# A change to a kernel

A Trainium2 kernel in Tile. Each change is traced through the code before it is run; then its result is given, and at the end why.

## The inputs

From the reference program:

~~~python
D_MODEL = 1024
BATCH = 1
SEQ = 1024
DEPTH = 2
GRID_W = 64
CTX_LEN = 256
HEAD_DIM = 64
ATTN_HEADS = 8
ATTN_KV_HEADS = 2
ATTN_GROUP = ATTN_HEADS // ATTN_KV_HEADS
ATTN_WIDTH = ATTN_HEADS * HEAD_DIM
KV_WIDTH = ATTN_KV_HEADS * HEAD_DIM
ATTN_SCALE = HEAD_DIM ** -0.5
Q_BLOCK = 128
ROPE_THETA = 10000.0
HYENA_WIDTH = 256
HYENA_ORDER = 2
SHORT_CONV = 3
FILTER_BANDS = 16
FILTER_EMB = 1 + 2 * FILTER_BANDS
FILTER_HIDDEN = 64
HYENA_TARGET = 1e-2
HYENA_FAST_DECAY_PCT = 0.3
HYENA_SLOW_DECAY_PCT = 1.5
HYENA_MIN_DECAY = math.log(HYENA_TARGET) / HYENA_SLOW_DECAY_PCT
HYENA_MAX_DECAY = math.log(HYENA_TARGET) / HYENA_FAST_DECAY_PCT
GLA_HEADS = 4
GLA_DK = 32
GLA_DV = 64
GLA_K_WIDTH = GLA_HEADS * GLA_DK
GLA_V_WIDTH = GLA_HEADS * GLA_DV
GLA_GATE_RANK = 16
GLA_GATE_TAU = 16.0
GLA_CHUNK = 64
MIX_WIDTH = ATTN_WIDTH + HYENA_WIDTH + GLA_V_WIDTH
FFN_HIDDEN = -(-8 * D_MODEL // (3 * 256)) * 256
N_MOD = 6
NORM_EPS = 1e-6
IN_WIDTH = sum(IN_SPLITS)
~~~

The reference program's inputs, by name, type and shape:

~~~text
x: float32 [1, 1024, 1024]
c: float32 [1, 1024]
ctx: float32 [1, 256, 1024]
c_ctx: float32 [1024]
ada_w: float32 [2, 1024, 6144]
ada_b: float32 [2, 6144]
norm1_g: float32 [2, 1024]
w_in: float32 [2, 1024, 2336]
q_norm_g: float32 [2, 64]
k_norm_g: float32 [2, 64]
hy_conv_w: float32 [2, 3, 768]
hy_conv_b: float32 [2, 768]
filt_w1: float32 [2, 33, 64]
filt_b1: float32 [2, 64]
filt_w2: float32 [2, 64, 64]
filt_b2: float32 [2, 64]
filt_w3: float32 [2, 64, 1024]
filt_freq: float32 [2, 64]
hy_bias: float32 [2, 2, 256]
gla_gate_w: float32 [2, 2, 16, 128]
gla_gate_b: float32 [2, 2, 128]
out_norm_g: float32 [2, 1024]
w_out: float32 [2, 1024, 1024]
norm2_g: float32 [2, 1024]
ffn_w1: float32 [2, 1024, 2816]
ffn_w3: float32 [2, 1024, 2816]
ffn_w2: float32 [2, 2816, 1024]
final_norm_g: float32 [1024]
~~~

## The kernel

This version passes the check below. Parts that the changes do not touch are left out, as marked.

~~~python
import math
from contextlib import ExitStack
import numpy as np
import concourse.bass as bass
import concourse.tile as tile
from concourse import mybir
F32 = mybir.dt.float32
F32R = mybir.dt.float32r
BF16 = mybir.dt.bfloat16
U32 = mybir.dt.uint32
AF = mybir.ActivationFunctionType
ALU = mybir.AluOpType
AX = mybir.AxisListType
P = 128
D = 1024
KC = D // P
NLAT, NCTX = 1024, 256
NTOK = NLAT + NCTX
BLK = [(0, 512), (512, 512), (1024, 256)]
DEPTH = 2
HID = 2816
NHC = HID // P
EPS = 1e-6
TWO_PI = 2.0 * math.pi
MAGIC = 1.5 * 2.0 ** 23
C_Q, C_K, C_V, C_HY, C_GQ, C_GK, C_GV, C_GR, C_GF = 0, 512, 640, 768, 1536, 1664, 1792, 2048, 2304
R_ADAB, R_N1, R_N2, R_CW, R_CB, R_HB, R_GB, R_ON, R_END = 0, 48, 56, 64, 82, 88, 92, 94, 102
def _round12(a):
    b = np.asarray(a, np.float32).view(np.uint32).astype(np.uint64)
    b = (b + 0x7FF + ((b >> 12) & 1)) & ~np.uint64(0xFFF)
    return b.astype(np.uint32).view(np.float32)
def _hilo(m):
    m = np.asarray(m, np.float64)
    hi = _round12(m.astype(np.float32))
    lo = _round12((m - hi).astype(np.float32))
    return hi, lo
def _pk(m):
    t, k = m.shape
    return np.stack([x.reshape(t // P, P, k).transpose(1, 0, 2).reshape(P, -1) for x in _hilo(m)])
def _consts():
# ... lines 41 to 58 left out
    c["c_hb"] = hb.reshape(P, 256)
    def half(L):
        k, s = np.arange(L // 2), np.arange(L // 2)
        return np.cos(np.pi * (2 * k[None] + 1) * (2 * s[:, None] + 1) / (2 * L))
# ... lines 63 to 92 left out
OFF = {}
# ... lines 94 to 97 left out
DFT_W = _o
class Builder:
    def __init__(self, tc, A, out, dbg=None):
        self.tc, self.nc, self.A, self.out = tc, tc.nc, A, out
        self.dbg = dbg or {}
        self.uid = 0
        self.epoch = None
    def nm(self, s):
        self.uid += 1
        return f"{s}_{self.uid}"
    def dump(self, name, ap):
        if name in self.dbg:
            self.nc.sync.dma_start(out=self.dbg[name], in_=ap)
    def pool(self, name, bufs=1, **kw):
        return self.tc.tile_pool(name=self.nm(name), bufs=bufs, **kw)
    def t(self, pool, shape, dt, tag, bufs=None):
        kw = {} if bufs is None else {"bufs": bufs}
        return pool.tile(shape, dt, name=self.nm(tag), tag=tag, **kw)
    def ps(self, role=None):
        role = self.role if role is None else role
        if role is None:
            role = self.cyc[self.nps % len(self.cyc)]
            self.nps += 1
        return self.psum.tile([P, 512], F32, name=self.nm("ps"), tag=f"ps{role}", bufs=2)
    def act_table(self, name):
        if self.epoch is not None:
            self.epoch.__exit__(None, None, None)
        ins = self.nc.scalar.preload_act_table_set(name)
        self.tc.keep_in_program_order(ins)
        self.epoch = self.tc.issue_after(getattr(ins, "ins", ins))
        self.epoch.__enter__()
    def mm(self, out, w, x, start, stop):
        self.nc.tensor.matmul(out, w, x, start=start, stop=stop)
    def mm3(self, out, w, x, start, stop):
        self.mm(out, w[0], x[0], start, False)
        self.mm(out, w[0], x[1], False, False)
        self.mm(out, w[1], x[0], False, stop)
    def tr(self, out, in_, n=P):
        self.nc.tensor.transpose(out, in_, self.ident[:n, :n])
    def lo(self, eng, out, x, hi):
        eng.tensor_tensor(out=out, in0=x, in1=hi.bitcast(F32), op=ALU.subtract)
    def rsqrt(self, pool, v, n, tag, eps=None):
# ... lines 140 to 151 left out
    def setup(self, es):
        nc, tc, A = self.nc, self.tc, self.A
        self.role, self.nps, self.cyc = None, 0, (0, 1, 2, 3)
        self.psum = es.enter_context(tc.tile_pool(name="psum", bufs=8, space=bass.MemoryType.PSUM))
        self.const = es.enter_context(tc.tile_pool(name="const", bufs=1, side="right"))
        self.dram = es.enter_context(tc.tile_pool(name="dram", bufs=1, space=bass.MemoryType.DRAM))
# ... lines 158 to 162 left out
        self.sel = self.t(cp, [P, 2, 2], F32, "sel")
# ... lines 164 to 192 left out
        self.sp_d = [self.t(d, [2, 2, P, 9, 256], F32, f"sp_d{l}") for l in range(DEPTH)]
        self.spc_d = self.t(d, [2, 2, P, 3, 256], F32, "spc_d")
        self.f2_d = self.t(d, [2, 64, NTOK], F32, "f2_d")
    def vectors(self, vp):
        nc, A = self.nc, self.A
        for srcs in ((("c", None, 8), ("c_ctx", None, 8), ("filt_b1", None, 1), ("filt_b2", None, 1), ("filt_freq", None, 1),
# ... lines 199 to 202 left out
            at, r = {}, 0
            for n, dst, cnt in srcs:
                cnt *= 1 if dst is None else DEPTH
                ds = " ".join("abc"[:len(A[n].shape)])
                flat = A[n].rearrange(f"{ds} -> ({ds})") if len(A[n].shape) > 1 else A[n]
                nc.sync.dma_start(out=raw[r:r + cnt], in_=flat.rearrange("(c p) -> c p", p=P))
                at[n] = r
# ... lines 210 to 212 left out
            if "c" in at:
                nc.scalar.activation(self.silc.rearrange("p k w -> p w k"), ps[:, 0:16].rearrange("p (w k) -> p w k", w=2), AF.Silu)
                nc.vector.tensor_copy(self.fvec, ps[:, 16:19])
                nc.vector.tensor_scalar_mul(self.fng, ps[:, at["final_norm_g"]:at["final_norm_g"] + 8], -0.5)
            for n, dst, cnt in srcs:
                if dst is not None:
                    o = ps[:, at[n]:at[n] + 2 * cnt].rearrange("p (l c) -> p l c", l=2)
                    nc.vector.tensor_scalar_mul(self.vecs[:, :, dst:dst + cnt], o, -0.5 if n == "out_norm_g" else 1.0)
    def ada_mod(self, l, part, c0, rows, ps):
        nc = self.nc
        m0, n = c0 // P, rows.shape[1] // P
        for m in range(n):
            self.tr(ps[:, 2 * m:2 * m + 2], rows[:, m * P:(m + 1) * P], 2)
        r = R_ADAB + part * 8 + m0
        b = self.vec[l][:, r:r + n].unsqueeze(2).to_broadcast([P, n, 2])
        nc.vector.tensor_tensor(out=self.mod[l][:, part * 8 + m0:part * 8 + m0 + n, :],
                                in0=ps[:, :2 * n].rearrange("p (a b) -> p a b", b=2), in1=b, op=ALU.add)
    def ada_pe(self, l, part, wp):
        nc = self.nc
        ps = [self.ps(), self.ps()]
        for k in range(KC):
            raw = self.t(wp, [P, D], F32, "ada", 3)
            nc.sync.dma_start(out=raw, in_=self.A["ada_w"][l, k * P:(k + 1) * P, part * D:(part + 1) * D])
            for i in range(2):
                self.mm(ps[i][:2], self.silc[:, k, :], raw[:, i * 512:(i + 1) * 512], k == 0, k == KC - 1)
        for i in range(2):
            rows = self.t(wp, [2, 512], F32, "adar", 1)
            nc.scalar.copy(rows, ps[i][:2])
            self.ada_mod(l, part, i * 512, rows, ps[i])
    def ada_dve(self, l, part, half, wp):
        nc = self.nc
        acc = self.t(wp, [P, 2, 512], F32, "adaacc", 1)
        c0 = half * 512
        for k in range(KC):
            raw = self.t(wp, [P, 512], F32, "adv", 2)
            nc.sync.dma_start(out=raw, in_=self.A["ada_w"][l, k * P:(k + 1) * P, part * D + c0:part * D + c0 + 512])
            for w in range(2):
                s = self.silc[:, k, w:w + 1]
                if k == 0:
                    nc.vector.tensor_scalar(out=acc[:, w], in0=raw, scalar1=s, scalar2=None, op0=ALU.mult)
                else:
                    nc.vector.scalar_tensor_tensor(out=acc[:, w], in0=raw, scalar=s, in1=acc[:, w], op0=ALU.mult, op1=ALU.add)
        ps = self.ps()
        for w in range(2):
            self.mm(ps[:2], self.sel[:, w], acc[:, w], w == 0, w == 1)
        rows = self.t(wp, [2, 512], F32, "adar", 1)
        nc.scalar.copy(rows, ps[:2])
        self.ada_mod(l, part, c0, rows, ps)
    def norm_scale(self, l, which):
        nc = self.nc
        sc = self.mod[l][:, (1 if which == 1 else 4) * 8:(1 if which == 1 else 4) * 8 + 8, :]
        g = self.vec[l][:, (R_N1 if which == 1 else R_N2):(R_N1 if which == 1 else R_N2) + 8]
        a = self.t(self.const, [P, 8, 2], F32, f"nsc{l}{which}")
        nc.vector.tensor_scalar(out=a, in0=sc, scalar1=-0.5, scalar2=-0.5, op0=ALU.mult, op1=ALU.add)
        nc.vector.tensor_tensor(out=a, in0=a, in1=g.unsqueeze(2).to_broadcast([P, 8, 2]), op=ALU.mult)
        return a
    def inv_rms(self, h, n, tp):
        nc = self.nc
        acc = self.t(tp, [P, 512], F32, "nacc", 1)[:, :n]
        for k in range(KC):
            if k == 0:
                nc.scalar.activation(acc, h[:, k, :], AF.Square)
            else:
                sq = self.t(tp, [P, 512], F32, "nsq", 2)[:, :n]
                nc.scalar.activation(sq, h[:, k, :], AF.Square)
                nc.vector.tensor_tensor(out=acc, in0=acc, in1=sq, op=ALU.add)
        ps = self.ps()[:, :n]
        self.mm(ps, self.onesd, acc, True, True)
        return self.rsqrt(tp, ps, n, "nr", EPS)
    def norm_u(self, h, u, n, scale, shift, tp):
        nc = self.nc
        r = self.inv_rms(h, n, tp)
        for k in range(KC):
            x = self.t(tp, [P, 512], F32, "nx", 2)[:, :n]
            nc.vector.scalar_tensor_tensor(out=x, in0=h[:, k, :], scalar=scale[:, k:k + 1], in1=r, op0=ALU.mult, op1=ALU.mult)
            nc.scalar.activation(u[:, 0, k, :], x, AF.Identity, bias=shift[:, k:k + 1])
            nc.vector.scalar_tensor_tensor(out=u[:, 1, k, :], in0=x, scalar=shift[:, k:k + 1], in1=u[:, 0, k, :].bitcast(F32),
                                           op0=ALU.add, op1=ALU.subtract)
    def load_w(self, wp, src, n, lo_eng=None, bufs=None):
        nc = self.nc
        raw = self.t(wp, [P, KC, P], F32, "raw")
        nc.sync.dma_start(out=raw[:, :, :n], in_=src.rearrange("(k p) c -> p k c", p=P))
        hl = self.t(wp, [P, 2, KC, P], F32R, "hl", bufs)
        self.split(raw[:, :, :n], hl[:, 0, :, :n], hl[:, 1, :, :n], lo_eng)
        return hl
    def split(self, raw, hi, lo, lo_eng=None):
        self.nc.scalar.copy(hi, raw)
        self.lo(lo_eng or self.nc.gpsimd, lo, raw, hi)
    def load_h(self, hp, xp):
        nc, A = self.nc, self.A
        self.h = [self.t(hp, [P, KC, n], F32, f"h{b}") for b, (o, n) in enumerate(BLK)]
        def load(tci):
            src = A["x"][0, tci * P:(tci + 1) * P] if tci < 8 else A["ctx"][0, (tci - 8) * P:(tci - 7) * P]
            x = self.t(xp, [P, D], F32, "x", 3)
            nc.sync.dma_start(out=x, in_=src)
            return x
        xs = [load(tci) for tci in range(3)]
        yield
        for tci in range(10):
            x = xs.pop(0) if xs else load(tci)
            b, o = min(tci // 4, 2), (tci % 4) * P
            for g in range(2):
                ps = self.ps()
                for k in range(4):
                    self.tr(ps[:, k * P:(k + 1) * P], x[:, (4 * g + k) * P:(4 * g + k + 1) * P])
                nc.scalar.copy(self.h[b][:, 4 * g:4 * g + 4, o:o + P], ps.rearrange("p (k t) -> p k t", t=P))
    def sin_arg(self, pool, ps, b, fr, n):
        nc = self.nc
# ... lines 321 to 328 left out
        for c in (c1, c2, c3):
            nc.vector.scalar_tensor_tensor(out=a, in0=k, scalar=-c, in1=a, op0=ALU.mult, op1=ALU.add)
        nc.vector.tensor_scalar(out=a, in0=a, scalar1=3.1415925, scalar2=-3.1415925, op0=ALU.min, op1=ALU.max)
        o = self.t(pool, [P, 512], F32, "nr", 2)[:, :n]
        nc.scalar.activation(o, a, AF.Sin)
        return o
    def filter_mlp(self, fp, tp):
        nc, A = self.nc, self.A
        w1 = self.t(fp, [33, P], F32, "fw1")
        w2 = self.t(fp, [P, P], F32, "fw2")
        zs = self.t(fp, [33, NTOK], F32, "fz")
        vb = self.fvec
        nc.gpsimd.memset(w2, 0.0)
# ... lines 342 to 347 left out
        for o, m in BLK:
            z = zs[:, o:o + m]
            ps = self.ps()[:, :m]
            self.mm(ps, w1, z, True, True)
            h1 = self.sin_arg(tp, ps, vb[:, 0:1], vb[:, 2:3], m)
            ps = self.ps()[:, :m]
            self.mm(ps, w2, h1, True, True)
            h2 = self.sin_arg(tp, ps, vb[:, 1:2], vb[:, 2:3], m)
            nc.sync.dma_start(out=self.f2_d.rearrange("l p t -> (l p) t")[:, o:o + m], in_=h2)
    def load_dft(self, hp):
        dft = self.t(hp, [P, 2, DFT_W], F32R, "dft", 1)
        for s in range(2):
            self.nc.gpsimd.dma_start(out=dft[:, s], in_=self.A["c_dft"][s])
        return dft
    def filter_body(self, l, kind, fp, dft):
        nc, A = self.nc, self.A
        lat = kind == "l"
        self.nsg = {512: 3, 256: 4, "my": 5}
        n, t0 = (NLAT, 0) if lat else (NCTX, NLAT)
        dst = self.sp_d[l] if lat else self.spc_d
        def pg():
            return self.t(fp, [P, 1024], F32, "pg", 5)
        X1 = self.t(fp, [P, NLAT], F32R, "X1", 1)
        X2 = self.t(fp, [64, NLAT], F32R, "X2", 1)
        raw = pg()
        for i in range(2):
            nc.sync.dma_start(out=raw[64 * i:64 * i + 64, :n], in_=self.f2_d[l][:, t0:t0 + n])
        nc.scalar.copy(X1[:, :n], raw[:, :n])
        self.lo(nc.vector, X2[:, :n], raw[0:64, :n], X1[0:64, :n])
        yield
        for order in range(2):
            W1 = self.t(fp, [P, 512], F32R, "W1", 1)
            wr = self.t(fp, [P, 512], F32, "sg512", self.nsg[512])
            for i in range(2):
                nc.sync.dma_start(out=wr[64 * i:64 * i + 64], in_=A["filt_w3"][l][:, order * 512:order * 512 + 512])
            nc.scalar.copy(W1, wr)
            self.lo(nc.vector, W1[64:P], wr[64:P], W1[64:P])
            for hf in range(2):
                win = pg()
                nc.sync.dma_start(out=win[:, :n], in_=A["c_w" + kind].rearrange("p (a t) -> p a t", a=2)[:, hf])
                hs = []
                for pn in range(2):
                    c0 = pn * 256 + hf * P
                    h = pg()
                    for o in range(0, n, 512):
                        m = min(512, n - o)
                        ps = self.ps()[:, :m]
                        self.mm(ps, W1[:, c0:c0 + P], X1[:, o:o + m], True, False)
                        self.mm(ps, W1[0:64, c0:c0 + P], X2[:, o:o + m], False, True)
                        nc.vector.tensor_tensor(out=h[:, o:o + m], in0=ps, in1=win[:, o:o + m], op=ALU.mult)
                    hs.append(h)
                hp, hn = hs
                hd, hc = pg()[:, :n], pg()[:, :n]
                rev = hn[:, :n][:, ::-1][:, 0:n - 1]
                nc.scalar.copy(hd[:, 0:1], hp[:, 0:1])
                nc.scalar.copy(hc[:, 0:1], hp[:, 0:1])
                nc.vector.tensor_tensor(out=hd[:, 1:n], in0=hp[:, 1:n], in1=rev, op=ALU.subtract)
                nc.gpsimd.tensor_tensor(out=hc[:, 1:n], in0=hp[:, 1:n], in1=rev, op=ALU.add)
                s, q = hc, 0
                for L, cyc in [(L, False) for L in (1024, 512, 256) if L <= n] + [(256, True)]:
                    if cyc:
                        d = s
                    elif L == n:
                        d = hd
                    else:
                        d, s = self.halves(s, L, fp)
                    nk = L // 256
                    sp = self.t(fp, [P, 4, 256], F32, "spo", 1)
                    r = self.rot[:, 14:19] if cyc else None
                    for k, ps in enumerate(self.forward(d, L, cyc, dft, fp)):
                        pv = ps.rearrange("p (a c) -> p a c", a=2)
                        t = self.t(fp, [P, 2, P], F32, "t1", 2)
                        if cyc:
                            cc, ss = r[:, 0:1], r[:, 1:2]
                            t4 = self.t(fp, [P, P], F32, "t4", 1)
                            nc.scalar.activation(t4, pv[:, 1], AF.Copy, scale=r[:, 4:5])
                            nc.vector.scalar_tensor_tensor(out=sp[:, 1, 0:P], in0=pv[:, 0], scalar=r[:, 3:4], in1=t4,
                                                           op0=ALU.mult, op1=ALU.add)
                            cs = r[:, 2:3]
# ... lines 427 to 430 left out
                        nc.scalar.activation(t, pv[:, ::-1], AF.Copy, scale=ss)
                        nc.vector.scalar_tensor_tensor(out=sp[:, k, 0:P], in0=pv[:, 0], scalar=cc, in1=t[:, 0],
                                                       op0=ALU.mult, op1=ALU.add)
                        nc.vector.scalar_tensor_tensor(out=sp[:, k, P:256], in0=pv[:, 1], scalar=cs, in1=t[:, 1],
                                                       op0=ALU.mult, op1=ALU.subtract)
                    out = dst[order, hf]
                    nc.sync.dma_start(out=out[:, q:q + nk], in_=sp[:, :nk])
                    if cyc:
                        nc.sync.dma_start(out=out[:, q + 1, 0:P], in_=sp[:, 1, 0:P])
                    q += nk
                yield
    def start(self, hp, sp, tp):
        x = self.load_h(hp, sp)
        next(x)
        mlp = self.filter_mlp(sp, tp)
        next(mlp)
        self.vectors(sp)
        for _ in mlp:
            pass
        self.act_table("natural_log_exp_and_others")
        for _ in x:
            pass
        self.ada_pe(0, 1, sp)
        for i in range(2):
            self.ada_dve(0, 0, i, sp)
    def phase1(self, l):
        nc, A = self.nc, self.A
        last = l == DEPTH - 1
        W = A["w_in"][l]
        with ExitStack() as es:
            u = []
            up = es.enter_context(self.pool("u", reuse_waits="tile"))
            wc = self.pool("w1a", 2, side="right" if l == 0 else "left", reuse_waits="tile")
            wp = wc.__enter__()
            if l == 0:
                hp = self.hpool.__enter__()
            with ExitStack() as st:
# ... lines 468 to 473 left out
                for b, (o, n) in enumerate(BLK):
                    w = 0 if b < 2 else 1
                    u.append(self.t(up, [P, 2, KC, n], F32R, f"u{b}"))
                    self.norm_u(self.h[b], u[b], n, a[:, :, w], self.mod[l][:, 0:8, w], tp)
                    if not (last and b == 2):
                        for k in range(KC):
                            nc.sync.dma_start(out=self.h_d[k][:, o:o + n], in_=self.h[b][:, k, :])
            self.hpool.__exit__(None, None, None)
            if l == 0:
                fc = self.pool("filt", reuse_waits="tile")
                fp = fc.__enter__()
                self.cyc = (0, 1)
                dft = self.load_dft(fp)
                for kind in "lc":
                    for _ in self.filter_body(0, kind, fp, dft):
                        pass
                self.cyc = (2, 3)
            tpc = self.pool("t1", 2, side="right" if l == 0 else "left", reuse_waits="tile")
            tp = tpc.__enter__()
            def fm(wp, c0, blocks, evict, n=P):
                hl = self.load_w(wp, W[:, c0:c0 + n], n)
                for b in blocks:
                    ps = self.ps()[:n, :BLK[b][1]]
                    for k in range(KC):
                        self.mm3(ps, (hl[:, 0, k, :n], hl[:, 1, k, :n]), (u[b][:, 0, k, :], u[b][:, 1, k, :]), k == 0, k == KC - 1)
                    evict(b, ps)
            allb = [0, 1, 2]
            latb = [0, 1] if last else allb
            v = self.vec[l]
            for m in range(6):
                x = self.t(tp, [P, NTOK + 4], F32, "cx")
                for c in (0, NLAT + 1, NLAT + 2, NTOK + 3):
                    nc.vector.memset(x[:, c:c + 1], 0.0)
                pos = [1, 513, NLAT + 3]
                def ev(b, ps, x=x):
                    nc.scalar.copy(x[:, pos[b]:pos[b] + BLK[b][1]], ps)
                fm(wp, C_HY + m * P, latb, ev)
                y = self.t(tp, [P, NTOK], F32, "cy", 1)
                for s0, d0, n in ((0, 0, NLAT), (NLAT + 2, NLAT, NCTX))[:1 if last else 2]:
                    yy = y[:, d0:d0 + n]
                    nc.vector.tensor_scalar(out=yy, in0=x[:, s0:s0 + n], scalar1=v[:, R_CW + m:R_CW + m + 1],
# ... lines 515 to 525 left out
            self.kvp = self.pool("kvp", 1, side="right", reuse_waits="tile")
            kvp = self.kvp.__enter__()
            self.kraw = self.t(kvp, [P, 10, P], F32, "kraw")
            self.vraw = self.t(kvp, [P, 10, P], F32, "vraw")
            self.gsc = self.t(kvp, [P, 2, 3, 10], F32, "gsc")
            wp = es.enter_context(self.pool("w1", 2, reuse_waits="tile"))
            with self.pool("t1g", 2, reuse_waits="tile") as tp:
                self.gla_prep(l, last, W, wp, tp, fm, u, allb, latb)
            with self.pool("t1q", 2, reuse_waits="tile") as tp, self.pool("adaw", 1, reuse_waits="tile") as awp:
                if l == 0:
                    for i in range(2):
                        self.ada_dve(0, 2, i, awp)
                self.qkv(l, last, W, wp, tp, u)
    def load_tm(self, wp, srcs):
        nc = self.nc
        hl = self.t(wp, [P, 2, KC, 288], F32R, "tm")
        o = 0
        for s in srcs:
            n = s.shape[1]
            for c in range(0, n, P):
                m = min(P, n - c)
                raw = self.t(wp, [P, KC, P], F32, "raw")
                nc.sync.dma_start(out=raw[:, :, :m], in_=s[:, c:c + m].rearrange("(k p) c -> p k c", p=P))
                self.split(raw[:, :, :m], hl[:, 0, :, o:o + m], hl[:, 1, :, o:o + m])
                o += m
        return hl, o
    def tm(self, u, hl, n, tci):
        b, o = min(tci // 4, 2), (tci % 4) * P
        ps = self.ps()[:, :n]
        for k in range(KC):
            x = (u[b][:, 0, k, o:o + P], u[b][:, 1, k, o:o + P])
            self.mm(ps, x[0], hl[:, 0, k, :n], k == 0, False)
            self.mm(ps, x[0], hl[:, 1, k, :n], False, False)
            self.mm(ps, x[1], hl[:, 0, k, :n], False, k == KC - 1)
        return ps
    def log_sigmoid(self, tp, out, ps, n, b=None):
        nc = self.nc
        e = self.t(tp, [P, 512], F32, "ge")[:, :n]
        nc.scalar.activation(e, ps, AF.Abs, bias=0.0 if b is None else b)
        nc.scalar.activation(e, e, AF.Exp, scale=-1.0)
        nc.scalar.activation(e, e, AF.Ln, bias=1.0)
        if b is None:
            nc.vector.scalar_tensor_tensor(out=out, in0=ps, scalar=0.0, in1=e, op0=ALU.min, op1=ALU.subtract)
        else:
            m = self.t(tp, [P, 512], F32, "gm")[:, :n]
            nc.vector.tensor_scalar(out=m, in0=ps, scalar1=b, scalar2=0.0, op0=ALU.add, op1=ALU.min)
            nc.vector.tensor_tensor(out=out, in0=m, in1=e, op=ALU.subtract)
    def gla_prep(self, l, last, W, wp, tp, fm, u, allb, latb):
# ... lines 574 to 577 left out
        for tci in range(10):
            ps = self.tm(u, hl, n, tci)
            g = self.t(tp, [P, 256], F32, "gv")
            nc.scalar.copy(g, ps[:, :256])
            nc.sync.dma_start(out=self.gv_d[:, tci], in_=g)
            nc.vector.tensor_copy(lrt[:, tci], ps[:, 256:288])
# ... lines 584 to 597 left out
        def evq(b, ps):
            nc.scalar.activation(q[:, BLK[b][0]:BLK[b][0] + BLK[b][1]], ps, AF.Copy, scale=32.0 ** -0.5)
        def evk(b, ps):
            nc.scalar.copy(k[:, BLK[b][0]:BLK[b][0] + BLK[b][1]], ps)
# ... lines 602 to 604 left out
            def evr(b, ps, m=m):
                o, n = BLK[b]
                g = self.t(tp, [P, 512], F32, "gr")[:, :n]
                self.log_sigmoid(tp, g, ps, n)
                nc.scalar.activation(g, g, AF.Exp)
                nc.vector.tensor_tensor(out=g, in0=ps, in1=g, op=ALU.mult)
                nc.sync.dma_start(out=self.gr_d[m][:, o:o + n], in_=g)
# ... lines 612 to 616 left out
        for d in range(2):
            la = self.t(tp, [P, NTOK], F32, "t5", 3)
            for o, n in BLK:
                ps = self.ps()[:, :n]
                self.mm(ps, gw[:, d], lr[:, o:o + n], True, True)
                self.log_sigmoid(tp, la[:, o:o + n], ps, n, v[:, R_GB + d:R_GB + d + 1])
            G = self.t(tp, [P, NTOK], F32, "t5", 3)
            if d == 0:
                nc.vector.tensor_tensor_scan(out=G, data0=rst[:, 0:NTOK], data1=la, initial=0.0, op0=ALU.mult, op1=ALU.add)
            else:
                nc.vector.tensor_tensor_scan(out=G[:, ::-1], data0=rst[:, 1:NTOK + 1][:, ::-1], data1=la[:, ::-1], initial=0.0,
                                             op0=ALU.mult, op1=ALU.add)
            G3 = G.rearrange("p (c t) -> p c t", t=P)
# ... lines 630 to 638 left out
            nc.vector.tensor_copy(cc, c[:, :, 0])
            nc.vector.tensor_tensor(out=G3, in0=G3, in1=cc.unsqueeze(2).to_broadcast([P, 10, P]), op=ALU.subtract)
            E = self.t(tp, [P, NTOK], F32, "t5", 3)
            nc.scalar.activation(E, G, AF.Exp, scale=1.0 / 16)
            nc.scalar.activation(G, G, AF.Exp, scale=-1.0 / 16)
            nc.gpsimd.tensor_tensor(out=E, in0=E, in1=q, op=ALU.mult)
            nc.gpsimd.tensor_tensor(out=G, in0=G, in1=k, op=ALU.mult)
            nc.sync.dma_start(out=self.gq_d[d], in_=E)
            nc.sync.dma_start(out=self.gk_d[d], in_=G)
    def qkv(self, l, last, W, wp, tp, u):
        nc, A = self.nc, self.A
        rope = self.t(tp, [P, 8, 2, 64], F32, "rope", 1)
        nc.sync.dma_start(out=rope, in_=A["c_rope"].rearrange("p (c s f) -> p c s f", c=8, s=2))
        tabs = []
        for nm in ("q_norm_g", "k_norm_g"):
            g = self.t(tp, [P, 64], F32, "g" + nm, 1)
            nc.sync.dma_start(out=g, in_=A[nm][l].unsqueeze(0).to_broadcast([P, 64]))
            tb = self.t(tp, [P, 2, 8, 64], F32, "tab" + nm, 1)
            nc.vector.tensor_tensor(out=tb[:, 0], in0=rope[:, :, 0], in1=g.unsqueeze(1).to_broadcast([P, 8, 64]), op=ALU.mult)
            gs = g.rearrange("p (h f) -> p h f", h=2)[:, ::-1, :].unsqueeze(1).to_broadcast([P, 8, 2, 32])
            nc.vector.tensor_tensor(out=tb[:, 1].rearrange("p c (h f) -> p c h f", h=2),
                                    in0=rope[:, :, 1].rearrange("p c (h f) -> p c h f", h=2), in1=gs, op=ALU.mult)
            tabs.append((g, tb))
        mh = self.t(tp, [P, 1], F32, "mh", 1)
        nc.vector.memset(mh, -0.5)
        def heads(ps, nh, which, tci, out, scale):
            g, tb = tabs[which]
            n = nh * 64
            p3 = ps.rearrange("p (h f) -> p h f", f=64)
            sq = self.t(tp, [P, 256], F32, "hsq")[:, :n]
            nc.scalar.activation(sq, ps, AF.Square)
            ss = self.t(tp, [P, 4], F32, "hss")[:, :nh]
            nc.vector.tensor_reduce(out=ss, in_=sq.rearrange("p (h f) -> p h f", f=64), op=ALU.add, axis=AX.X)
            k = 1.0 / scale ** 2
            nc.vector.tensor_scalar(out=ss, in0=ss, scalar1=k / 64, scalar2=EPS * k, op0=ALU.mult, op1=ALU.add)
            nc.gpsimd.tensor_tensor(out=ss, in0=ss, in1=mh.to_broadcast([P, nh]), op=ALU.pow)
            x = self.t(tp, [P, 256], F32, "hx")[:, :n].rearrange("p (h f) -> p h f", f=64)
            nc.vector.tensor_tensor(out=x, in0=p3, in1=ss.unsqueeze(2).to_broadcast([P, nh, 64]), op=ALU.mult)
            if tci >= 8:
                nc.vector.tensor_tensor(out=out, in0=x, in1=g.unsqueeze(1).to_broadcast([P, nh, 64]), op=ALU.mult)
                return
            y = self.t(tp, [P, 256], F32, "hy")[:, :n].rearrange("p (h f) -> p h f", f=64)
            sw = x.rearrange("p h (s f) -> p h s f", s=2)[:, :, ::-1, :]
            nc.gpsimd.tensor_tensor(out=y.rearrange("p h (s f) -> p h s f", s=2), in0=sw,
                                    in1=tb[:, 1, tci].rearrange("p (s f) -> p s f", s=2).unsqueeze(1).to_broadcast([P, nh, 2, 32]),
                                    op=ALU.mult)
            nc.vector.tensor_tensor(out=x, in0=x, in1=tb[:, 0, tci].unsqueeze(1).to_broadcast([P, nh, 64]), op=ALU.mult)
            nc.vector.tensor_tensor(out=out, in0=x, in1=y, op=ALU.add)
        hl, n = self.load_tm(wp, [W[:, C_K:C_K + 256]])
        for tci in range(10):
            ps = self.tm(u, hl, n, tci)
            nc.scalar.copy(self.vraw[:, tci], ps[:, P:2 * P])
            heads(ps[:, :P], 2, 1, tci, self.kraw[:, tci].rearrange("p (h f) -> p h f", f=64), 1.0)
        for half in range(2):
            hl, n = self.load_tm(wp, [W[:, C_Q + half * 256:C_Q + half * 256 + 256]])
            for tci in range(8 if last else 10):
                ps = self.tm(u, hl, n, tci)
                o = self.t(tp, [P, 4, 64], F32, "ho")
                heads(ps, 4, 0, tci, o, 0.125)
                for h in range(4):
                    nc.sync.dma_start(out=self.q_d[half * 4 + h][:, tci], in_=o[:, h])
    def headnorm(self, tp, o, chunk, b0, n, l, v=None, gate=None):
        nc = self.nc
        if v is None:
            sq = self.t(tp, [P, 512], F32, "hn")[:, :n]
            nc.scalar.activation(sq, o, AF.Square)
            v = self.ps()[:, :n]
            self.mm(v, self.blk, sq, True, True)
            r = self.rsqrt(tp, v, n, "hr", EPS)
        else:
# ... lines 709 to 714 left out
    def attn_kv(self, ap, kvh):
        nc = self.nc
        K1 = self.t(ap, [P, NTOK], F32R, "K1")
        K2 = self.t(ap, [65, NTOK], F32R, "K2")
        kd = self.t(ap, [P, 10, 2, 64], F32, "kd", 1)
        src = self.kraw[:, :, kvh * 64:kvh * 64 + 64]
# ... lines 721 to 723 left out
        for b, (o, n) in enumerate(BLK):
# ... lines 725 to 727 left out
            hi = self.t(ap, [P, 512], F32, "khi", 1)[:, :n]
            nc.scalar.copy(K1[:, o:o + n], ps)
            nc.scalar.copy(K2[0:64, o:o + n], ps[0:64])
            nc.vector.tensor_copy(hi[64:P], K1[64:P, o:o + n].bitcast(F32))
            nc.vector.tensor_tensor(out=K1[64:P, o:o + n], in0=ps[64:P], in1=hi[64:P], op=ALU.subtract)
        V = []
        for j in range(2):
            t = self.t(ap, [P, 10, P], F32, f"V{j}")
            nc.scalar.copy(t[:, :, 64 * j:64 * j + 64], self.vraw[:, :, kvh * 64:kvh * 64 + 64])
            nc.gpsimd.memset(t[:, :, 64 - 64 * j:P - 64 * j], 1.0)
            V.append(t)
        return K1, K2, V
    def attn_q(self, last, ap, h, ops, b):
# ... lines 741 to 743 left out
        nt, c0 = n // P, o // P
# ... lines 745 to 749 left out
        Z = self.zt[self.nz % 3]
        self.nz += 1
        mx = self.t(ap, [P, 4, 3], F32, "mx", 2)
        ps = self.ps(0)[:, :n]
# ... lines 754 to 764 left out
        ps = self.ps(0)[:, :n]
# ... lines 766 to 769 left out
    def attn_o(self, ap, h, ops, b, Q, ot, v):
# ... lines 771 to 775 left out
        X = self.ps(2)[:, :n]
# ... lines 777 to 788 left out
    def attention(self, l, last, ap, np_):
# ... lines 790 to 795 left out
        for kvh in range(2):
            ops = self.attn_kv(ap, kvh)
            yield
            for pr in range(2):
                for b in blks:
# ... lines 801 to 803 left out
                    Q = [self.attn_q(last, ap, h0 + j, ops, b) for j in range(2)]
# ... lines 805 to 808 left out
                    yield
    def hyena(self, l, last, hp, np_, dft):
        nc = self.nc
        self.nsg = {512: 5, 256: 6, "my": 8}
        jobs = [("l", NLAT, 0)] + ([] if last else [("c", NCTX, NLAT)])
        for kind, n, t0 in jobs:
# ... lines 815 to 823 left out
    def sig(self, hp, L):
        if L == 1024:
            return self.t(hp, [P, 1024], F32, "pg", 5)
        return self.t(hp, [P, L], F32, f"sg{L}", self.nsg[L])
    def halves(self, s, L, hp):
        nc = self.nc
        d, c = self.sig(hp, L), self.sig(hp, L)
        nc.vector.tensor_tensor(out=d, in0=s[:, 0:L], in1=s[:, L:2 * L], op=ALU.subtract)
        nc.gpsimd.tensor_tensor(out=c, in0=s[:, 0:L], in1=s[:, L:2 * L], op=ALU.add)
        return d, c
    def mat(self, dft, nm, i, c0, w, cols):
        o = OFF[nm] + i * w + c0
        return dft[:, 0, o:o + cols], dft[:, 1, o:o + cols]
    def forward(self, d, L, cyc, dft, hp):
        nc = self.nc
        h = L // 2
# ... lines 840 to 856 left out
        for k in range(nk):
# ... lines 858 to 865 left out
            yield ps
    def hyena_conv(self, l, kind, n, t0, order, hf, z, dft, hp):
        nc = self.nc
        spec = (self.sp_d[l] if kind == "l" else self.spc_d)[order, hf]
# ... lines 870 to 932 left out
    def gla(self, l, last, gp, np_):
# ... lines 934 to 947 left out
        for d in range(2):
            order = [8, 9] + list(range(8)) if d == 0 else [9, 8] + list(range(7, -1, -1))
            S = None
            for i, c in enumerate(order):
# ... lines 952 to 963 left out
                if S is None:
                    S = kv
                else:
# ... lines 967 to 969 left out
                    S = S2
# ... lines 971 to 1014 left out
    def phase2(self, l):
        last = l == DEPTH - 1
        with ExitStack() as es:
            ap = es.enter_context(self.pool("attn", reuse_waits="tile"))
            np_ = es.enter_context(self.pool("hn", 2, reuse_waits="tile"))
            dp = self.pool("dft", 1, reuse_waits="tile")
            dft = self.load_dft(dp.__enter__())
            at = self.attention(l, last, ap, np_)
            def step(g):
                self.role = 3
                r = next(g, "end")
                self.role = None
                return r
            step(at)
            with self.pool("hy", 1, reuse_waits="tile") as hp:
                hy = self.hyena(l, last, hp, np_, dft)
                done = False
                while not done:
                    step(at)
                    done = step(hy) == "end"
            if not last:
                with self.pool("filt", 1, reuse_waits="tile") as fp:
                    f = self.filter_body(l + 1, "l", fp, dft)
                    step(f)
                    done = False
                    while not done:
                        step(at)
                        done = step(f) == "end"
            dp.__exit__(None, None, None)
            with self.pool("gla", 1, reuse_waits="tile") as gp:
                gl = self.gla(l, last, gp, np_)
                while True:
                    a = step(at)
                    g = step(gl)
                    if a == "end" and g == "end":
                        break
        self.kvp.__exit__(None, None, None)
    def phase3(self, l):
        nc, A = self.nc, self.A
        last = l == DEPTH - 1
        blks = [0, 1] if last else [0, 1, 2]
        self.hpool = self.pool("h", 1, side="right")
        hp = self.hpool.__enter__()
# ... lines 1058 to 1062 left out
        with ExitStack() as es:
# ... lines 1064 to 1066 left out
            ws = []
            for m in range(8):
                raw = self.t(wp, [P, KC, P], F32, "raw")
                nc.sync.dma_start(out=raw, in_=A["w_out"][l][:, m * P:(m + 1) * P].rearrange("(k p) c -> p k c", p=P))
                hl = self.t(wo, [P, 2, KC, P], F32R, "wo")
                self.split(raw, hl[:, 0], hl[:, 1])
                ws.append(hl)
            if l == 0:
                awp = es.enter_context(self.pool("adaw", 1))
                for part in (3, 4, 5):
                    for i in range(2):
                        self.ada_dve(0, part, i, awp)
            for b in blks:
                o, n = BLK[b]
                w = 0 if b < 2 else 1
                ys = []
                for k in range(KC):
                    raw = self.t(yp, [P, 512], F32, "yr", 3)[:, :n]
                    nc.sync.dma_start(out=raw, in_=self.y_d[k][:, o:o + n])
                    y = self.t(yp, [P, 2, 512], F32R, "y", 10)
                    self.split(raw, y[:, 0, :n], y[:, 1, :n], nc.vector)
                    ys.append(y)
                for m in range(8):
                    ps = self.ps()[:, :n]
                    for k in range(KC):
                        self.mm3(ps, (ws[m][:, 0, k], ws[m][:, 1, k]), (ys[k][:, 0, :n], ys[k][:, 1, :n]), k == 0, k == KC - 1)
                    h = self.h[b][:, m, :]
                    nc.vector.scalar_tensor_tensor(out=h, in0=ps, scalar=self.mod[l][:, 16 + m, w:w + 1], in1=h,
                                                   op0=ALU.mult, op1=ALU.add)
    def phase4(self, l):
        nc, A = self.nc, self.A
        last = l == DEPTH - 1
        blks = [0, 1] if last else [0, 1, 2]
        with ExitStack() as es:
            up = es.enter_context(self.pool("u2"))
            u = {b: self.t(up, [P, 2, KC, BLK[b][1]], F32R, f"u{b}") for b in blks}
            a = self.norm_scale(l, 2)
            with self.pool("n2", 2) as tp:
                for b in blks:
                    w = 0 if b < 2 else 1
                    self.norm_u(self.h[b], u[b], BLK[b][1], a[:, :, w], self.mod[l][:, 24:32, w], tp)
            self.act_table("silu_and_others")
            wp = es.enter_context(self.pool("w4", 2, reuse_waits="tile"))
            gp = es.enter_context(self.pool("g", 2, reuse_waits="tile"))
            nt = NLAT if last else NTOK
            ada = [] if last else [(p, i) for p in range(6) for i in range(2)]
            awp = None if last else es.enter_context(self.pool("adaw", 1, reuse_waits="tile"))
            for m0 in range(0, NHC, 2):
                gs, w2s = [], []
                for m in range(m0, m0 + 2):
                    c = slice(m * P, (m + 1) * P)
                    g = self.t(gp, [P, 2, nt], F32R, "g")
                    w1 = self.load_w(wp, A["ffn_w1"][l][:, c], P, bufs=3)
                    w3 = self.load_w(wp, A["ffn_w3"][l][:, c], P, bufs=3)
                    raw = self.t(wp, [P, KC, P], F32, "raw")
                    nc.sync.dma_start(out=raw.rearrange("p a b -> p (a b)"), in_=A["ffn_w2"][l][c, :])
                    w2 = self.t(wp, [P, 2, KC, P], F32R, "w2")
                    self.split(raw, w2[:, 0], w2[:, 1])
                    for b in blks:
                        o, n = BLK[b]
                        p1, p3 = self.ps()[:, :n], self.ps()[:, :n]
                        for ps, wt in ((p1, w1), (p3, w3)):
                            for k in range(KC):
                                self.mm3(ps, (wt[:, 0, k], wt[:, 1, k]), (u[b][:, 0, k], u[b][:, 1, k]), k == 0, k == KC - 1)
                        s = self.t(gp, [P, 512], F32, "s", 2)[:, :n]
                        nc.scalar.activation(s, p1, AF.Silu)
                        nc.vector.tensor_tensor(out=s, in0=p3, in1=s, op=ALU.mult)
                        nc.scalar.copy(g[:, 0, o:o + n], s)
                        self.lo(nc.vector, g[:, 1, o:o + n], s, g[:, 0, o:o + n])
                    gs.append(g)
                    w2s.append(w2)
                for b in blks:
                    o, n = BLK[b]
                    w = 0 if b < 2 else 1
                    for k in range(KC):
                        ps = self.ps()[:, :n]
                        for i in range(2):
                            self.mm3(ps, (w2s[i][:, 0, k], w2s[i][:, 1, k]), (gs[i][:, 0, o:o + n], gs[i][:, 1, o:o + n]),
                                     i == 0, i == 1)
                        h = self.h[b][:, k, :]
                        nc.vector.scalar_tensor_tensor(out=h, in0=ps, scalar=self.mod[l][:, 40 + k, w:w + 1], in1=h,
                                                       op0=ALU.mult, op1=ALU.add)
                for _ in range(2 if m0 == 0 else 1):
                    if ada:
                        self.ada_dve(l + 1, *ada.pop(0), awp)
    def finish(self):
        nc = self.nc
        with self.pool("fin", 2) as tp:
            for b in range(2):
                o, n = BLK[b]
                r = self.inv_rms(self.h[b], n, tp)
                for k in range(KC):
                    h = self.h[b][:, k, :]
                    nc.vector.scalar_tensor_tensor(out=h, in0=h, scalar=self.fng[:, k:k + 1], in1=r, op0=ALU.mult, op1=ALU.mult)
                for j in range(n // P):
                    ot = self.t(tp, [P, D], F32, "ot")
                    for g in range(2):
                        ps = self.ps()
                        for k in range(4):
                            self.tr(ps[:, k * P:(k + 1) * P], self.h[b][:, 4 * g + k, j * P:(j + 1) * P])
                        nc.scalar.copy(ot[:, g * 512:(g + 1) * 512], ps)
                    nc.sync.dma_start(out=self.out[0, o + j * P:o + (j + 1) * P], in_=ot)
        self.hpool.__exit__(None, None, None)
    def build(self):
        with ExitStack() as es:
# ... lines 1172 to 1179 left out
            self.act_table("natural_log_exp_and_others")
            self.finish()
            self.epoch.__exit__(None, None, None)
_INS = ["x", "c", "ctx", "c_ctx", "ada_w", "ada_b", "norm1_g", "w_in", "q_norm_g", "k_norm_g", "hy_conv_w", "hy_conv_b",
        "filt_w1", "filt_b1", "filt_w2", "filt_b2", "filt_w3", "filt_freq", "hy_bias", "gla_gate_w", "gla_gate_b",
        "out_norm_g", "w_out", "norm2_g", "ffn_w1", "ffn_w3", "ffn_w2", "final_norm_g"]
def kernel(**inputs):
    import concourse.bacc as bacc
    from concourse.bass_utils import run_bass_kernel_spmd
    nc = bacc.Bacc("TRN2", target_bir_lowering=False, num_devices=1)
    arrays, A = {}, {}
    data = {n: np.ascontiguousarray(inputs[n]) for n in _INS}
    data.update({n: np.ascontiguousarray(a) for n, a in _consts().items()})
    for n, a in data.items():
        arrays[f"in_{n}"] = a
        A[n] = nc.dram_tensor(f"in_{n}", a.shape, mybir.dt.from_np(a.dtype), kind="ExternalInput").ap()
    out = nc.dram_tensor("out_0", (1, NLAT, D), F32, kind="ExternalOutput").ap()
# ... lines 1197 to 1201 left out
~~~

## The check

Each version is built for the chip and then run in the instruction-level simulator with its race detector on. The run must end, and the outputs must be finite and agree with the reference within bounds. A version can fail by a data race, a semaphore race, a deadlock, NaN or inf, wrong values, a read of memory that it has not written, or a refusal by the build. The simulator fills memory that was never written with NaN and refuses most reads of bytes that still belong to an earlier tile. Tile gives a tile its slot at its first write; tiles of one tag take their slots in the order in which the code first writes them, while other ready work may be reordered; a deadlock over slots is found when the kernel is built.

## Change 1, to the kernel above

~~~diff
--- before.py
+++ after.py
@@ -239,9 +239,9 @@
             rows = self.t(wp, [2, 512], F32, "adar", 1)
             nc.scalar.copy(rows, ps[i][:2])
             self.ada_mod(l, part, i * 512, rows, ps[i])
-    def ada_dve(self, l, part, half, wp):
-        nc = self.nc
-        acc = self.t(wp, [P, 2, 512], F32, "adaacc", 1)
+    def ada_dve(self, l, part, half, wp, accs=1):
+        nc = self.nc
+        acc = self.t(wp, [P, 2, 512], F32, "adaacc", accs)
         c0 = half * 512
         for k in range(KC):
             raw = self.t(wp, [P, 512], F32, "adv", 2)
@@ -252,12 +252,14 @@
                     nc.vector.tensor_scalar(out=acc[:, w], in0=raw, scalar1=s, scalar2=None, op0=ALU.mult)
                 else:
                     nc.vector.scalar_tensor_tensor(out=acc[:, w], in0=raw, scalar=s, in1=acc[:, w], op0=ALU.mult, op1=ALU.add)
-        ps = self.ps()
-        for w in range(2):
-            self.mm(ps[:2], self.sel[:, w], acc[:, w], w == 0, w == 1)
-        rows = self.t(wp, [2, 512], F32, "adar", 1)
-        nc.scalar.copy(rows, ps[:2])
-        self.ada_mod(l, part, c0, rows, ps)
+        def finish():
+            ps = self.ps()
+            for w in range(2):
+                self.mm(ps[:2], self.sel[:, w], acc[:, w], w == 0, w == 1)
+            rows = self.t(wp, [2, 512], F32, "adar", 1)
+            nc.scalar.copy(rows, ps[:2])
+            self.ada_mod(l, part, c0, rows, ps)
+        return finish
     def norm_scale(self, l, which):
         nc = self.nc
         sc = self.mod[l][:, (1 if which == 1 else 4) * 8:(1 if which == 1 else 4) * 8 + 8, :]
@@ -359,21 +361,20 @@
         for s in range(2):
             self.nc.gpsimd.dma_start(out=dft[:, s], in_=self.A["c_dft"][s])
         return dft
-    def filter_body(self, l, kind, fp, dft):
+    def filter_body(self, l, kinds, fp, dft):
         nc, A = self.nc, self.A
-        lat = kind == "l"
         self.nsg = {512: 3, 256: 4, "my": 5}
-        n, t0 = (NLAT, 0) if lat else (NCTX, NLAT)
-        dst = self.sp_d[l] if lat else self.spc_d
         def pg():
             return self.t(fp, [P, 1024], F32, "pg", 5)
-        X1 = self.t(fp, [P, NLAT], F32R, "X1", 1)
-        X2 = self.t(fp, [64, NLAT], F32R, "X2", 1)
-        raw = pg()
-        for i in range(2):
-            nc.sync.dma_start(out=raw[64 * i:64 * i + 64, :n], in_=self.f2_d[l][:, t0:t0 + n])
-        nc.scalar.copy(X1[:, :n], raw[:, :n])
-        self.lo(nc.vector, X2[:, :n], raw[0:64, :n], X1[0:64, :n])
+        X1 = self.t(fp, [P, NTOK], F32R, "X1", 1)
+        X2 = self.t(fp, [64, NTOK], F32R, "X2", 1)
+        for kind in kinds:
+            n, t0 = (NLAT, 0) if kind == "l" else (NCTX, NLAT)
+            raw = pg()
+            for i in range(2):
+                nc.sync.dma_start(out=raw[64 * i:64 * i + 64, :n], in_=self.f2_d[l][:, t0:t0 + n])
+            nc.scalar.copy(X1[:, t0:t0 + n], raw[:, :n])
+            self.lo(nc.vector, X2[:, t0:t0 + n], raw[0:64, :n], X1[0:64, t0:t0 + n])
         yield
         for order in range(2):
             W1 = self.t(fp, [P, 512], F32R, "W1", 1)
@@ -382,7 +383,10 @@
                 nc.sync.dma_start(out=wr[64 * i:64 * i + 64], in_=A["filt_w3"][l][:, order * 512:order * 512 + 512])
             nc.scalar.copy(W1, wr)
             self.lo(nc.vector, W1[64:P], wr[64:P], W1[64:P])
-            for hf in range(2):
+            for hf, kind in [(hf, kind) for hf in range(2) for kind in kinds]:
+                lat = kind == "l"
+                n, t0 = (NLAT, 0) if lat else (NCTX, NLAT)
+                dst = self.sp_d[l] if lat else self.spc_d
                 win = pg()
                 nc.sync.dma_start(out=win[:, :n], in_=A["c_w" + kind].rearrange("p (a t) -> p a t", a=2)[:, hf])
                 hs = []
@@ -392,8 +396,8 @@
                     for o in range(0, n, 512):
                         m = min(512, n - o)
                         ps = self.ps()[:, :m]
-                        self.mm(ps, W1[:, c0:c0 + P], X1[:, o:o + m], True, False)
-                        self.mm(ps, W1[0:64, c0:c0 + P], X2[:, o:o + m], False, True)
+                        self.mm(ps, W1[:, c0:c0 + P], X1[:, t0 + o:t0 + o + m], True, False)
+                        self.mm(ps, W1[0:64, c0:c0 + P], X2[:, t0 + o:t0 + o + m], False, True)
                         nc.vector.tensor_tensor(out=h[:, o:o + m], in0=ps, in1=win[:, o:o + m], op=ALU.mult)
                     hs.append(h)
                 hp, hn = hs
@@ -452,7 +456,7 @@
             pass
         self.ada_pe(0, 1, sp)
         for i in range(2):
-            self.ada_dve(0, 0, i, sp)
+            self.ada_dve(0, 0, i, sp)()
     def phase1(self, l):
         nc, A = self.nc, self.A
         last = l == DEPTH - 1
@@ -484,9 +488,8 @@
                 fp = fc.__enter__()
                 self.cyc = (0, 1)
                 dft = self.load_dft(fp)
-                for kind in "lc":
-                    for _ in self.filter_body(0, kind, fp, dft):
-                        pass
+                for _ in self.filter_body(0, "cl", fp, dft):
+                    pass
                 self.cyc = (2, 3)
             tpc = self.pool("t1", 2, side="right" if l == 0 else "left", reuse_waits="tile")
             tp = tpc.__enter__()
@@ -532,10 +535,8 @@
             with self.pool("t1g", 2, reuse_waits="tile") as tp:
                 self.gla_prep(l, last, W, wp, tp, fm, u, allb, latb)
             with self.pool("t1q", 2, reuse_waits="tile") as tp, self.pool("adaw", 1, reuse_waits="tile") as awp:
-                if l == 0:
-                    for i in range(2):
-                        self.ada_dve(0, 2, i, awp)
-                self.qkv(l, last, W, wp, tp, u)
+                ada = [] if last else [self.ada_dve(0, 2, i, awp, 2) for i in range(2)]
+                self.qkv(l, last, W, wp, tp, u, ada)
     def load_tm(self, wp, srcs):
         nc = self.nc
         hl = self.t(wp, [P, 2, KC, 288], F32R, "tm")
@@ -645,7 +646,7 @@
             nc.gpsimd.tensor_tensor(out=G, in0=G, in1=k, op=ALU.mult)
             nc.sync.dma_start(out=self.gq_d[d], in_=E)
             nc.sync.dma_start(out=self.gk_d[d], in_=G)
-    def qkv(self, l, last, W, wp, tp, u):
+    def qkv(self, l, last, W, wp, tp, u, ada):
         nc, A = self.nc, self.A
         rope = self.t(tp, [P, 8, 2, 64], F32, "rope", 1)
         nc.sync.dma_start(out=rope, in_=A["c_rope"].rearrange("p (c s f) -> p c s f", c=8, s=2))
@@ -691,6 +692,9 @@
             heads(ps[:, :P], 2, 1, tci, self.kraw[:, tci].rearrange("p (h f) -> p h f", f=64), 1.0)
         for half in range(2):
             hl, n = self.load_tm(wp, [W[:, C_Q + half * 256:C_Q + half * 256 + 256]])
+            if half == 1:
+                for f in ada:
+                    f()
             for tci in range(8 if last else 10):
                 ps = self.tm(u, hl, n, tci)
                 o = self.t(tp, [P, 4, 64], F32, "ho")
@@ -1073,9 +1077,8 @@
                 ws.append(hl)
             if l == 0:
                 awp = es.enter_context(self.pool("adaw", 1))
-                for part in (3, 4, 5):
-                    for i in range(2):
-                        self.ada_dve(0, part, i, awp)
+                ada = [(part, i) for part in (3, 4, 5) for i in range(2)]
+            fin = None
             for b in blks:
                 o, n = BLK[b]
                 w = 0 if b < 2 else 1
@@ -1093,6 +1096,10 @@
                     h = self.h[b][:, m, :]
                     nc.vector.scalar_tensor_tensor(out=h, in0=ps, scalar=self.mod[l][:, 16 + m, w:w + 1], in1=h,
                                                    op0=ALU.mult, op1=ALU.add)
+                    if l == 0 and m % 3 == 1:
+                        if fin:
+                            fin()
+                        fin = self.ada_dve(0, *ada.pop(0), awp, 2) if ada else None
     def phase4(self, l):
         nc, A = self.nc, self.A
         last = l == DEPTH - 1
@@ -1111,6 +1118,7 @@
             nt = NLAT if last else NTOK
             ada = [] if last else [(p, i) for p in range(6) for i in range(2)]
             awp = None if last else es.enter_context(self.pool("adaw", 1, reuse_waits="tile"))
+            fin = None
             for m0 in range(0, NHC, 2):
                 gs, w2s = [], []
                 for m in range(m0, m0 + 2):
@@ -1147,8 +1155,11 @@
                         nc.vector.scalar_tensor_tensor(out=h, in0=ps, scalar=self.mod[l][:, 40 + k, w:w + 1], in1=h,
                                                        op0=ALU.mult, op1=ALU.add)
                 for _ in range(2 if m0 == 0 else 1):
-                    if ada:
-                        self.ada_dve(l + 1, *ada.pop(0), awp)
+                    if fin:
+                        fin()
+                    fin = self.ada_dve(l + 1, *ada.pop(0), awp) if ada else None
+            if fin:
+                fin()
     def finish(self):
         nc = self.nc
         with self.pool("fin", 2) as tp:
~~~

### Trace

**Step 1. The hunks in order.**
- `ada_dve`: new argument `accs` sets the slots of tag `adaacc`; the PSUM part (`ps`, `adar`, `ada_mod`) moves into a returned closure `finish`.
- `filter_body`: `kind` becomes `kinds`; `X1`, `X2` widen from 1024 to 1280 columns; the loop runs over (hf, kind); X slices gain `t0`.
- `start`: the closure is called at once.
- `phase1`: one `filter_body(0, "cl", ...)` call replaces two; `ada_dve(0, 2, i, awp, 2)` closures go to `qkv`, which calls them when `half == 1`.
- `phase3`: the six `ada_dve` calls move into the m loop at `m % 3 == 1`, with `adaacc` at 2 slots and a carried `fin`.
- `phase4`: the closure is carried over one m0 trip, with a last `if fin: fin()`.

**Step 2. Closure capture.** Does `finish` see values of a later call? `acc`, `c0`, `l`, `part` and `wp` are locals of one `ada_dve` call, and each call makes its own frame. The `w` in `finish` is its own local. So the closures for i=0 and i=1 hold c0=0 and c0=512 with their own `acc`. Every call site uses the returned value: `start` calls it with `()`, the others store it. No result is dropped unless a loop loses it, which the next steps count.

**Step 3. `phase1` and `qkv`.** `ada = [] if last else [...]` gives two closures at l=0 and none at l=1. Both accumulators are live together, and `accs` is 2: i=0 takes slot 0, i=1 slot 1. With one slot the second `tensor_scalar` would wait for a release that comes only later in program order; two slots close that. `adv` has 2 slots over 16 loads, each released by its two DVE ops. In `qkv`, `if half == 1: for f in ada: f()` runs once, before the tci loop, so no `ps` of `tm` is open. Each `finish` takes one `ps`, writes `ps[:2]`, copies to `rows`, then transposes back into `ps`; `adar` has one slot, and the second copy waits for the first's four transposes, all earlier in order. The pool `adaw` is still open, as the call is inside its `with`. `mod[0]` columns 16..23 are read first in `phase3` (`16 + m`), after this. Closed.

**Step 4. `phase3` count.** At l=0, blks has 3 entries.
- b=0: m=1 starts (3,0); m=4 finishes it and starts (3,1); m=7 finishes that and starts (4,0).
- b=1: m=1 finishes (4,0), starts (4,1); m=4 finishes (4,1), starts (5,0); m=7 finishes (5,0), starts (5,1).
- b=2: m=1 finishes (5,1); `ada` is empty, so `fin = None`; m=4 and m=7 do nothing.

All six are finished. `ada` and `awp` are defined only under `l == 0`, and the new block is guarded by `l == 0 and`, so no NameError at l=1. At most one accumulator is open before the next starts, within 2 slots. Does any of `phase3` read parts 3 to 5? It reads only `16 + m`, part 2. `phase4` reads parts 3, 4 and 5 (24:32, `norm_scale` 32:40, `40 + k`), all after. Closed.

**Step 5. `phase4` count.** `range(0, 22, 2)` gives 11 trips; the first has two inner turns, so 12 turns and 12 pairs. Turn 1: `fin` None, start. Turn 2: finish 1, start 2. Turn 12 (m0=20): finish 11, start 12. The last `fin()` finishes 12, inside the `with`, so `awp` is open. `accs` stays 1: `fin()` reads `acc` by matmul before the next `ada_dve` writes, so the single slot is freed by an instruction ahead in program order. `fin`'s matmul sits behind the trip's own matmuls, whose evictions precede the next accumulation on the Vector engine. No cycle. At l=1 `ada` is empty and `fin` stays None. `mod[1]` is read first in `phase1(1)`.

**Step 6. `filter_body` reads and writes.** For "cl": c has n=256, t0=1024; it writes X1[:, 1024:1280] and X2 likewise. l writes 0:1024. Reads: c, o=0, m=256: 1024:1280. l: o=0 reads 0:512, o=512 reads 512:1024. Everything read was written. In `phase2` the call passes "l", one character, so only 0:1024 is written and read. The operand dtype stays F32R, written by `nc.scalar.copy` and `self.lo` as before; the matmul output is at most 512 columns, one bank.

Does `dst` follow the kind? It is reset in every trip, so `dst[order, hf]` goes to `spc_d` for c. For c, L runs (256, False), (256, True): q=0 with nk=1, then q=1, and `out[:, q + 1, 0:P]` is index 2 of 3. For l: nk 4, 2, 1, 1, so q ends at 7 for cyc, index 8 of 9. In bounds.

**Step 7. Slots and yields in the filter.** `pg` has 5 slots. At the start two `raw` tiles; then each trip writes win, h, h, hd, hc, and an l trip one more, the tile that `sig` gives `forward` at L=1024. Trip 1 (c): its five take slots as the raws and earlier ones release; the raws are released after `X2`'s subtract, before any matmul needs more. For the next trip (l), win waits for c's first-freed tile, whose readers are all ahead. Is anything of one trip needed by the next? Only `W1` and X1/X2, in other tags. `halves` at L=512 takes two `sg512` of 3 slots, beside `wr`, which is done after the `W1` subtract. No tile is held across a trip, and within an l trip the last reads of win and of both h are ahead of the write of `forward`'s `pg` tile, so no cycle. The yield stays per trip; with "l" in `phase2` it is 1 + 4 as earlier, so attention is stepped as often. Parts of `forward` and of the cyc lines are left out; their operands d, L, cyc, dft are unaltered.

**Step 8. Space.** Growth: X1 and X2 each 1024 bytes more per partition, 2 KiB in `filt`; `adaacc` 4096 more in `phase1`'s and `phase3`'s `adaw`. In `phase3`, visible: h 40 KiB, wo 64 KiB if 8 slots, y 40, yr 6, adaw 14, raw 4 or 8; about 172, with room under about 208. In `phase1`'s last block: u 80, kvp about 10, w1 about 60, t1q about 21, adaw 14, about 185 plus constants. For `filt` beside u and w1a, `DFT_W` is not printed, so that total cannot be formed; a 2 KiB rise there remains the open risk.

**Step 9. PSUM and tables.** `finish` takes `ps` by `self.ps()` in the role cycle, written and released in order, with `start` on w == 0 and stop on w == 1. The bank is its own, so no other group's bits are cleared: the Trainium skill says a first matmul clears the whole bank over the written quadrants. The Scalar engine only copies in `finish`; the skill says copy is filler in every table set, so moving it among sets is harmless.

**Step 10. Weighing.** No fault was found in values, slots or lifetimes. The riskiest new access is the shared one-slot or two-slot `adaacc` held over other work; `if fin: fin()` ahead of the next `ada_dve`, and `accs` of 2 in `qkv`, close it. What is left is an unseen space total. The forecast is that the version passes.

Verdict before the run: it passes the check (chance of passing: 83 in 100).

### Result

The version passed the check.

## Why change 1 passed

A near version read memory that it had not written, or went out of bounds:

~~~text
RuntimeError: Attempt to read data for sbuf tensor mod1_13_87 (id: 18) accessed memory that's uninitialized
~~~

From that version to this one:

~~~diff
--- before.py
+++ after.py
@@ -1119,5 +1119,5 @@
             ada = [] if last else [(p, i) for p in range(6) for i in range(2)]
             awp = None if last else es.enter_context(self.pool("adaw", 1, reuse_waits="tile"))
-            fins = []
+            fin = None
             for m0 in range(0, NHC, 2):
                 gs, w2s = [], []
@@ -1155,7 +1155,10 @@
                         nc.vector.scalar_tensor_tensor(out=h, in0=ps, scalar=self.mod[l][:, 40 + k, w:w + 1], in1=h,
                                                        op0=ALU.mult, op1=ALU.add)
-                for f in fins:
-                    f()
-                fins = [self.ada_dve(l + 1, *ada.pop(0), awp) for _ in range(min(len(ada), 2 if m0 == 0 else 1))]
+                for _ in range(2 if m0 == 0 else 1):
+                    if fin:
+                        fin()
+                    fin = self.ada_dve(l + 1, *ada.pop(0), awp) if ada else None
+            if fin:
+                fin()
     def finish(self):
         nc = self.nc
~~~

The easiest place to break is `phase4`, where each accumulation's PSUM half now runs one turn late. Something must therefore finish the last one after the loop.

`ada` holds 12 pairs and there are 11 trips with 12 inner turns. Turn 12 (m0=20) runs `fin()` for pair 11 and starts pair 12, (5, 1). Only the closing `if fin:` / `fin()` after the loop writes its part of `self.mod[l + 1]`. That is `part * 8 + m0` = 40 + 4, columns 44 to 47.

The near version lacked that line. Its `for f in fins: f()` ran before each new list was made. Two closures were made at m0=0 and one at each of the ten later trips, so 12 were made. Two ran at m0=2 and one at each of m0=4 to 20, so 11 ran and (5, 1) was dropped. The message says `mod1_13_87` "accessed memory that's uninitialized", which fits those four columns. The reader is likely `self.mod[l][:, 40 + k, w:w + 1]` at k=4 in `phase4(1)`, since the message does not name it.

The deciding rule comes from the code: every `ada_dve` call must have its returned `finish` called before the columns of `mod` that it writes are read. `phase3` meets it too, because its turn at b=2, m=1 finishes (5, 1).

On a chip. No chip run of this version is shown, and a pass in the simulator leaves that open.

The trace in hindsight. The forecast was right. Step 5 decided it: it counted 12 turns for 12 pairs and found that the last `fin()` finishes pair 12 inside the `with`. Step 4's count for `phase3` likewise holds, six started and six finished. 

The pass settles the space doubt of step 8, which rested on the unprinted `DFT_W`: the build found room. It also settles, for the simulator only, what step 7 left to unseen lines of `forward` and of the cyc branch.

To carry over. When a call is split into a start and a returned closure that runs one turn later, count the closures made and the closures run, and look for what runs the last one before its result is read: a later turn, as in `phase3`, or, if no turn is left, a line after the loop.
